# A change to a kernel

A Trainium2 kernel in Tile. Each change is traced through the code before it is run; then its result is given, and at the end why.

## The inputs

From the reference program:

~~~python
D_MODEL = 1024
BATCH = 1
SEQ = 256
DEPTH = 2
CHUNK = 64
HEAD_DIM = 64
QBLOCK = 128
ROPE_THETA = 10000.0
EPS = 1e-6
NEG = -1e30
A_HEADS = 8
IDX_HEADS = 4
IDX_DIM = 64
IDX_TOPK_MAX = 256
B_HEADS = 8
B_PAST_CHUNKS = 8
B_REL_CLIP = 256
C_HEADS = 8
D_HEADS = 8
D_KV_HEADS = 2
D_GROUP = D_HEADS // D_KV_HEADS
D_WINDOW = 128
D_WINDOW_CHUNKS = -(-D_WINDOW // CHUNK)
D_FF = 2816
CONV_WIDTH = 3
N_EVEN = (DEPTH + 1) // 2
N_ODD = DEPTH // 2
EVEN_SPLITS = (A_HEADS * HEAD_DIM, A_HEADS * HEAD_DIM, A_HEADS * HEAD_DIM,
               IDX_HEADS * IDX_DIM, IDX_DIM, IDX_HEADS,
               B_HEADS * HEAD_DIM, B_HEADS * HEAD_DIM, B_HEADS * HEAD_DIM)
ODD_SPLITS = (C_HEADS * HEAD_DIM, C_HEADS * HEAD_DIM, C_HEADS * HEAD_DIM, C_HEADS,
              D_HEADS * HEAD_DIM, D_KV_HEADS * HEAD_DIM, D_KV_HEADS * HEAD_DIM)
EVEN_IN = sum(EVEN_SPLITS)
ODD_IN = sum(ODD_SPLITS)
EVEN_OUT = (A_HEADS + B_HEADS) * HEAD_DIM
DEPTH_2 = 1
CONV_CH = D_MODEL
CONV_K = 31
def setup_inputs(seed=0):
    out = dict(first_inputs(seed))
    for name, value in second_inputs(seed + 1).items():
        if name != "x":
            out[name + "_2"] = value
    return out
def setup_inputs(seed=0):
    import zlib
    import numpy as np
    out = dict(_drawn_inputs(seed))
    spreads = {}
    factors = {'sinks': 8.0,
     'conv_dw_b_2': 8.0,
     'conv_ln_g_2': 3.172,
     'conv_ln_b_2': 26.839,
     'delta_norm_g_2': 3.784,
     'g_pl_2': 23.722,
     'g_pl_proj_2': 9.739,
     'g_ffn_2': 2.715}
    for name, (base, spread) in spreads.items():
        noise = np.random.default_rng([zlib.crc32(name.encode()), seed]).standard_normal(out[name].shape)
        drawn = base * np.exp(spread * noise) if base else spread * noise
        out[name] = jnp.asarray(drawn.astype(out[name].dtype))
    for name, factor in factors.items():
        out[name] = (out[name] * factor).astype(out[name].dtype)
    return out
~~~

## The kernel

This version passes the check below. Parts that the changes do not touch are left out, as marked.

~~~python
from contextlib import ExitStack
import numpy as np
import concourse.bacc as _bacc
import concourse.bass as bass
import concourse.tile as tile
from concourse import mybir
from concourse._compat import with_exitstack
from concourse.bass_utils import run_bass_kernel_spmd
F32 = mybir.dt.float32
FR = mybir.dt.float32r
BF = mybir.dt.bfloat16
I32 = mybir.dt.int32
AF = mybir.ActivationFunctionType
OP = mybir.AluOpType
AX = mybir.AxisListType
PSUM = bass.MemoryType.PSUM
T = 256
D = 1024
DFF = 2816
NEG = -1e30
EPS = 1e-6
LN_EPS = 1e-5
SEQ = """g0 s e g1 k0 k1 h k2 k3 n p0 p1 v0 d0 p2 v1 d1 v2 p3 d2 g2 z0 z1 v3 d3 g3 z2 u0 u1 z3 u2 u3 v4 y0 v5 y1 y2 v6 y3 o
v7 l x0 x1 x2 x3""".split()
NATIVE = ("b0", "a0", "q0", "k0")
XF, XE, XO, XL = 1, 1, 1, 1
XR = 1
P_NAT, P_UP, P_DN, P_OUT, P_ODD = 2, 2, 2, 2, 2
def up_down(up, down):
    s = []
    for i in range(11):
        s += [(up, 0, 8, 256 * i, 256), (up, 0, 8, DFF + 256 * i, 256)]
    for i in range(4):
        s += [(down, k0, nk, 256 * i, 256) for k0, nk in ((0, 8), (8, 7), (15, 7))]
    return s
def weight_spec():
    w8 = lambda n, cols: [(n, 0, 8, c, 256) for c in cols]
    halves = lambda n, k0: [(n, k0, 4, 0, 512), (n, k0, 4, 512, 512)]
    s = [("even_in", 0, 8, 1792, 68)] + w8("even_in", (1536, 1860, 2116, 2372, 2628, 2884, 3140))
    s += w8("even_in", (0, 256, 512, 768, 1024, 1280))
    s += halves("even_out", 4) + halves("even_out", 0)
    s += up_down("up0", "down0")
    s += [("odd_in", 0, 8, 1536, 8)] + w8("odd_in", (1544, 1800, 2056)) + w8("odd_in", range(0, 1536, 256))
    s += halves("odd_out", 4) + halves("odd_out", 0)
    s += up_down("up1", "down1")
    first = {"g": (1024, 0), "k": (3072,), "p": (2048, 4096), "z": (5120,), "x": (6176,), "y": (7200,)}
    for q in SEQ:
        s += w8("in2", [c + 256 * int(q[1]) for c in first.get(q[0], ())])
        if q == "e":
            s += [("in2", 0, 8, 6144, 32)]
        if q == "o":
            s += w8("delta_out", range(0, 1024, 256))
    s += w8("conv_out", range(0, 1024, 256))
    s += w8("o", range(0, 1024, 256))
    u = up_down("up2", "down2")
    s += u[:2] + [("pl_proj", 0, 2, 0, 1024)] + u[2:]
    s += w8("pl_gate", range(0, 1024, 256))
    return s
def columns():
    off, o = {}, 0
    for n, w in (("g_mix0", 8), ("g_mix1", 8), ("g_ffn0", 8), ("g_ffn1", 8), ("g_out", 8), ("g_mix2", 8),
                 ("g_ffn2", 8), ("g_pl", 8), ("cw0", 132), ("cw1", 132), ("cb0", 44), ("cb1", 44),
                 ("dw", 248), ("dwb", 8), ("lng", 8), ("lnb", 8), ("qkvw", 120), ("dng", 1),
                 ("klg", 64), ("klb", 64), ("fb", 8), ("sink", 8), ("alog", 16), ("dtb", 16)):
        off[n] = (o, w)
        o += w
    return off, o
def constants():
    p = np.arange(128)
    c = {}
    c["ident"] = np.eye(128, dtype=np.float32)
    inv = np.float32(1.0) / (np.float32(10000.0) ** (np.arange(0, 64, 2, dtype=np.float32) / np.float32(64)))
    ang = np.arange(T, dtype=np.float32)[:, None] * inv[None, :].astype(np.float32)
    cos, sin = np.cos(ang).astype(np.float32), np.sin(ang).astype(np.float32)
    c["cos"] = np.concatenate([cos, cos], 1).reshape(2, 128, 64).transpose(1, 0, 2).reshape(128, 128)
    c["sin"] = np.concatenate([-sin, sin], 1).reshape(2, 128, 64).transpose(1, 0, 2).reshape(128, 128)
    blocks = ((0, 0), (1, 0), (1, 1))
    chunk = [np.where((k * 128 + p[None, :]) // 64 <= (q * 128 + p[:, None]) // 64, 0.0, NEG) for q, k in blocks]
    win = []
    for q, k in blocks:
        d = (q * 128 + p[:, None]) // 64 - (k * 128 + p[None, :]) // 64
        win.append(np.where((d >= 0) & (d <= 2), 0.0, NEG))
    c["mchunk"] = np.concatenate(chunk, 1)
    c["mwin"] = np.concatenate(win, 1)
    c["mcaus"] = np.where(p[None, :] <= p[:, None], 0.0, NEG)
    c["le"] = (p[:, None] <= p[None, :]) * 1.0
    c["ge"] = (p[:, None] >= p[None, :]) * 1.0
    c["lt"] = (p[:, None] < p[None, :]) * 1.0
    c["gt"] = (p[:, None] > p[None, :]) * 1.0
    c["mf"] = np.where(p[:, None] <= p[None, :], 0.0, NEG)
    c["mb"] = np.where(p[:, None] >= p[None, :], 0.0, NEG)
    lev = []
    a, b = p[:, None] % 64, p[None, :64]
    for e in range(6):
        w = 1 << e
        low = lambda r, c: (r // (2 * w) == c // (2 * w)) & (r // w % 2 == 1) & (c // w % 2 == 0)
        lev += [(a == b) * 1.0 - low(a, b), (a == b) * 1.0 - low(b, a)]
    c["lev"] = np.concatenate(lev, 1)
    return c
CONST_A = ("ident", "cos", "sin", "mcaus", "le", "ge", "lt", "gt", "mf", "mb")
NGAIN = 64
def const_layout():
    c = constants()
    off, o = {}, 0
    for n in CONST_A:
        off[n] = (o, c[n].shape[1])
        o += c[n].shape[1]
    return c, off, o
MMB = 3
WARM = 13
F16 = mybir.dt.float16
WSZ = 8 * 256
class Weights:
    def __init__(self, nc, flat, spec, raw, hi, lo):
        self.nc, self.flat, self.spec = nc, flat, spec
        self.rawp, self.hip, self.lop = raw, hi, lo
        self.i, self.off = 0, 0
        self.extra, self.nraw, self.turn, self.rturn = None, 0, 0, 0
        self.ready = []
    def more(self, pool, n, nraw=0):
        self.extra, self.nraw, self.turn, self.rturn = (pool, n), nraw, 0, 0
    def rings(self):
        if self.extra is None:
            return self.hip, self.lop, {}
        self.turn += 1
        p, n = self.extra
        if (self.turn - 1) % (n + 2) < 2:
            return self.hip, self.lop, {}
        return p, p, {"bufs": n}
    def raw(self, name, t=None):
        n, k0, nk, c0, w = self.spec[self.i]
        assert n == name, (n, name)
        p, kw = self.rawp, {}
        if self.extra is not None and self.nraw:
            self.rturn += 1
            if (self.rturn - 1) % (self.nraw + 2) >= 2:
                p, kw = self.extra[0], {"bufs": self.nraw}
        if t is None:
            t = p.tile([128, WSZ], F32, tag="raw", name=f"raw{self.i}", **kw)
        self.nc.sync.dma_start(t[:, :nk * w], bass.AP(tensor=self.flat.tensor, offset=self.flat.offset + self.off,
                                                      ap=[[nk * w, 128], [1, nk * w]]))
        self.i += 1
        self.off += 128 * nk * w
        return t[:, :nk * w].rearrange("p (k c) -> p k c", k=nk)
    def prepare(self, name, parts=1):
        self.ready.append(self.split(name, parts))
    def split(self, name, parts=1):
        if self.ready:
            return self.ready.pop(0)
        r = self.raw(name)
        nk, w = r.shape[1], r.shape[2]
        hp, lp, kw = self.rings()
        hi = hp.tile([128, WSZ], FR, tag="hi", name=f"hi{self.i}", **kw)[:, :nk * w]
        lo = lp.tile([128, WSZ], FR, tag="lo", name=f"lo{self.i}", **kw)[:, :nk * w]
        hi, lo = (t.rearrange("p (k c) -> p k c", k=nk) for t in (hi, lo))
        n = -(-nk // parts)
        for a in range(0, nk, n):
            b = min(nk, a + n)
            self.nc.scalar.copy(hi[:, a:b], r[:, a:b])
            self.nc.vector.tensor_tensor(lo[:, a:b], r[:, a:b], hi[:, a:b].bitcast(F32), OP.subtract)
        return hi, lo
@with_exitstack
def emit(ctx, tc, A):
    nc = tc.nc
    V, S, PE = nc.vector, nc.scalar, nc.tensor
    pool = lambda name, bufs, **k: ctx.enter_context(tc.tile_pool(name=name, bufs=bufs, **k))
    cp, sp = pool("cp", 1), pool("sp", 1)
    W = Weights(nc, A["wts"], weight_spec(), pool("raw", 2), pool("hi", 2), pool("lo", 2))
    banks = {}
    def phase(stack, name, tags):
        p = stack.enter_context(tc.tile_pool(name=name, bufs=1, space=PSUM))
        banks.clear()
        banks.update({t: (p, t, n) for t, n in tags.items()})
    def bank(tag, name):
        p, tag, n = banks[tag]
        return p.tile([128, 512], F32, tag=tag, name=name, bufs=n)
    poff, npar = columns()
    gain = cp.tile([128, NGAIN], F32, name="gain")
    nc.sync.dma_start(gain, A["gain"])
    h = cp.tile([128, 8, T], F32, name="h")
    for k in range(0, 8, 2):
        nc.sync.dma_start(h[:, k:k + 2], A["xT"][:, k:k + 2])
    hgp = pool("hgp", 1)
    hg = hgp.tile([128, 8, T], F32, tag="hg", name="hg")
    xp = pool("xp", 1)
    new_xs = lambda: xp.tile([128, 8, 512], FR, tag="xs0", name="xs0")
    xs1 = cp.tile([128, 8, 512], FR, name="xs1")
    acc = cp.tile([128, T], F32, name="acc")
    ones = cp.tile([128, 128], F32, name="ones")
    V.memset(ones, 1.0)
    onesm = cp.tile([128, 128], F32, name="onesm")
    V.memset(onesm, 1.0 / D)
    S.activation(acc[:, :1], ones[:, :1], AF.Square)
    _, coff, ncst = const_layout()
    cst = cp.tile([128, ncst], F32, name="cst")
    par = cp.tile([128, npar - NGAIN], F32, name="par")
    C = {n: cst[:, o:o + w] for n, (o, w) in coff.items()}
    Pm = {n: gain[:, o:o + w] if o < NGAIN else par[:, o - NGAIN:o - NGAIN + w] for n, (o, w) in poff.items()}
    ident = C["ident"]
    def mm(out, lhsT, rhs, start=True, stop=True):
        PE.matmul(out, lhsT=lhsT, rhs=rhs, start=start, stop=stop, skip_group_check=True)
    def transpose(out, in_):
        PE.transpose(out, in_, ident)
    def mmA(out, w, xs, m, k0=0, start=True, stop=True, ks=None):
        hi, lo = w
        ks = range(hi.shape[1]) if ks is None else ks
        for n, k in enumerate(ks):
            a, b = hi[:, k, 128 * m:128 * m + 128], lo[:, k, 128 * m:128 * m + 128]
            x = xs(k) if callable(xs) else xs[:, k0 + k]
            mm(out, a, x[:, :T], start and n == 0, False)
            mm(out, a, x[:, T:], False, False)
            mm(out, b, x[:, :T], False, stop and n == len(ks) - 1)
    def mmN(out, raw, x, m):
        n = raw.shape[1]
        for k in range(n):
            mm(out, raw[:, k, 128 * m:128 * m + 128], x[:, k], k == 0, k == n - 1)
    def mmB(out, w, xs, j, c0=0, cn=None):
        hi, lo = w
        nk, cn = hi.shape[1], cn or hi.shape[2]
        for k in range(nk):
            xh, xl = xs[:, k, 128 * j:128 * j + 128], xs[:, k, T + 128 * j:T + 128 * j + 128]
            mm(out, xh, hi[:, k, c0:c0 + cn], k == 0, False)
            mm(out, xh, lo[:, k, c0:c0 + cn], False, False)
            mm(out, xl, hi[:, k, c0:c0 + cn], False, k == nk - 1)
    def split_into(xs_k, src, scale=None):
        if scale is None:
            S.copy(xs_k[:, :T], src)
            V.tensor_tensor(xs_k[:, T:], src, xs_k[:, :T].bitcast(F32), OP.subtract)
        else:
            S.activation(xs_k[:, :T], src, AF.Copy, scale=scale)
            V.scalar_tensor_tensor(xs_k[:, T:], src, scale, xs_k[:, :T].bitcast(F32), OP.mult, OP.subtract)
    def small(n, name, bufs=2):
        return sp.tile([128, n], F32, tag=name, name=name, bufs=bufs)
    def rsqrt(out, m, n):
        t, mh = small(32, "nw_t")[:, :n], small(32, "nw_m")[:, :n]
        V.tensor_scalar(t.bitcast(I32), m.bitcast(I32), 1, None, OP.logical_shift_right)
        V.tensor_scalar(out.bitcast(I32), t.bitcast(I32), -1, 0x5F3759DF, OP.mult, OP.add)
        V.tensor_scalar(mh, m, -0.5, None, OP.mult)
        for _ in range(3):
            V.tensor_tensor(t, out, out, OP.mult)
            V.tensor_tensor(t, t, mh, OP.mult)
            V.scalar_tensor_tensor(out, t, 1.5, out, OP.add, OP.mult)
    def square_acc(k, src, dst, **scale):
        q = dst if k == 0 else sp.tile([128, T], F32, tag="sq", name="sq", bufs=2)
        S.activation(q, src, AF.Square, **scale)
        if k:
            V.tensor_tensor(dst, dst, q, OP.add)
    def mean_cols(a):
        ps = bank("t", "mc")
        for j in range(2):
            mm(ps[:, j:j + 1], a[:, 128 * j:128 * j + 128], onesm[:, 0:1])
        return ps[:, :2]
    def row_bcast(col, name):
        dg = sp.tile([128, T], F32, tag="diag", name="diag", bufs=1)
        for j in range(2):
            V.tensor_scalar(dg[:, 128 * j:128 * j + 128], ident, col[:, j:j + 1], None, OP.mult)
        ps = bank("t", name)
        mm(ps[:, :T], ones, dg)
        return ps[:, :T]
    def rstd_cols(a, eps=EPS):
        m, r = small(2, "rm"), small(2, "rs", 3)
        V.tensor_scalar(m, mean_cols(a), eps, None, OP.add)
        rsqrt(r, m, 2)
        return r
    def rstd_row(r):
        t = sp.tile([128, T], F32, tag="rsb", name="rsb", bufs=2)
        S.copy(t, row_bcast(r, "rb"))
        return t
    def residual(k, ps):
        V.tensor_tensor(h[:, k], h[:, k], ps, OP.add)
        square_acc(k, h[:, k], acc)
    def scaled_xs(rb, keep=False):
        for k in range(8):
            t = hg[:, k] if keep else sp.tile([128, T], F32, tag="xh", name="xh", bufs=2)
            V.tensor_tensor(t, hg[:, k], rb, OP.mult)
            split_into(xs1[:, k], t)
    def pieces_A(name, xs, n, use, parts=None):
        for i in range(n):
            w = W.split(name, parts or P_ODD)
            ps = bank("mm", "mmA")
            for m in range(2):
                mmA(ps[:, T * m:T * m + T], w, xs, m)
            for m in range(2):
                use(2 * i + m, ps[:, T * m:T * m + T])
    def ffn(up, dn, g, conv, beside=None):
        with ExitStack() as st:
            fp = st.enter_context(tc.tile_pool(name=up, bufs=1))
            if XF:
                W.more(fp, XF, XR if conv is not None else 0)
                st.callback(lambda: setattr(W, "extra", None))
            phase(st, up + "p", {"mm": 6, "t": 2})
            def scale(dst, ps):
                V.tensor_tensor(dst.rearrange("p (m t) -> p m t", m=2), ps.rearrange("p (m t) -> p m t", m=2),
                                rb[:, None, :].to_broadcast([128, 2, T]), OP.mult)
            for k in range(8):
                if conv is None:
                    split_into(xs1[:, k], h[:, k], g[:, k:k + 1])
                else:
                    S.activation(hg[:, k], h[:, k], AF.Copy, scale=g[:, k:k + 1])
            rb = rstd_row(rstd_cols(acc))
            hid = fp.tile([128, 22, 512], FR, tag="hid", name="hid")
            for i in range(11):
                src = []
                native = i == 0 and conv is not None
                for q in range(2):
                    ps = bank("mm", "mmU")
                    w = W.raw(up) if native else W.split(up, P_UP)
                    for m in range(2):
                        if native:
                            mmN(ps[:, T * m:T * m + T], w, hg, m)
                        else:
                            mmA(ps[:, T * m:T * m + T], w, xs1, m)
                    src.append(ps)
                if i == 0 and beside is not None:
                    beside()
                if native:
                    scaled_xs(rb)
                if native or conv is None:
                    for q in range(2):
                        t = fp.tile([128, 512], F32, tag=f"cv{q}" if conv is None else "sil", name="uns", bufs=2)
                        scale(t, src[q])
                        src[q] = t
                if conv is not None:
                    cw, cb = conv
                    for q in range(2):
                        a = fp.tile([128, 512], F32, tag=f"cv{q}", name="cv", bufs=2)
# ... lines 327 to 334 left out
                s = fp.tile([128, 512], F32, tag="sil", name="sil", bufs=2)
# ... lines 336 to 341 left out
            for i in range(4):
                ps = bank("mm", "mmD")
                k0 = 0
                for a in range(3):
                    w = W.split(dn, P_DN)
                    for m in range(2):
                        mmA(ps[:, T * m:T * m + T], w, hid, m, k0, a == 0 and m == 0, a == 2)
# ... lines 349 to 351 left out
    QB = ((0, 128), (128, 384))
    def attend(hd, qT, kT, v, logits, ap, y, sink):
# ... lines 354 to 356 left out
        L = logits(hd, ps)
        nm = small(2, "at_nm", 3)
        for j, (a, b) in enumerate(QB):
            V.tensor_reduce(nm[:, j:j + 1], L[:, a:b], AX.X, OP.max, negate=True)
        if sink is not None:
            V.tensor_scalar(nm, nm, sink[1][:, hd:hd + 1], None, OP.min)
        pr = ap.tile([128, 384], F32, tag="at_p", name="at_p", bufs=3)
        sm = small(2, "at_sm", 3)
        for j, (a, b) in enumerate(QB):
            S.activation(pr[:, a:b], L[:, a:b], AF.Exp, bias=nm[:, j:j + 1], accum_out=sm[:, j:j + 1])
        if sink is not None:
            es = small(2, "at_es", 3)
            S.activation(es, nm, AF.Exp, bias=sink[0][:, hd:hd + 1])
# ... lines 370 to 376 left out
        pT = ap.tile([128, 384], F32, tag="at_pT", name="at_pT", bufs=3)
        S.copy(pT, tp[:, :384])
        mm(y, v(0), pT[:, 0:256], True, False)
        mm(y[:, 128:256], v(1), pT[:, 256:384], False, True)
    def attention(qT, kT, vN, logits, ap, ys, k0, kv=lambda hd: hd, sink=None):
        for p in range(4):
            yp = bank("y", "at_y")
            for hd in (2 * p, 2 * p + 1):
                o, c = 64 * (hd % 2), kv(hd)
                attend(hd, qT[o:o + 64, p], kT(hd, o), lambda kb: vN[:, kb, 64 * c:64 * c + 64], logits, ap,
                       yp[o:o + 64, :T], sink)
            split_into(ys[:, k0 + p], yp[:, :T])
    def out_proj(name, ys, first):
        ac = [bank("mm", "mmO") for _ in range(4)]
        dst = lambda m: ac[m // 2][:, T * (m % 2):T * (m % 2) + T]
        for c in range(2):
            w = W.split(name, P_OUT)
            for k in range(4):
                for m in range(4):
                    mmA(dst(4 * c + m), w, ys, m, first, k == 0 and m % 2 == 0, False, ks=[k])
        w = [W.split(name, P_OUT) for _ in range(2)]
        for k in range(2):
            for m in range(8):
                mmA(dst(m), w[m // 4], ys, m % 4, 4 - first, False, False, ks=[k])
        for m in range(8):
            mmA(dst(m), w[m // 4], ys, m % 4, 4 - first, False, True, ks=[2, 3])
            if m % 2:
                residual(m - 1, dst(m - 1))
                residual(m, dst(m))
    def rope(dst, src, nh, ap):
# ... lines 407 to 410 left out
        b = ap.tile([128, 2, 512], F32, tag="rope", name="rope", bufs=1)[:, :, :n]
# ... lines 412 to 419 left out
    def to_feat(dst, src, n):
        for a in range(0, n, 2):
            ps = bank("s", "tf")
            w = min(2, n - a)
            for b in range(w):
                for j in range(2):
                    transpose(ps[:, T * b + 128 * j:T * b + 128 * j + 128], src[:, j, 128 * (a + b):128 * (a + b) + 128])
            S.copy(dst[:, a:a + w], ps[:, :T * w].rearrange("p (a t) -> p a t", a=w))
    def nat(name, xs, *parts):
        w = W.split(name, P_NAT)
        for j in range(2):
            ps = bank("mm", "mmB")
            mmB(ps[:, :w[0].shape[2]], w, xs, j)
            for d, dc, a, n, rr in parts:
                S.activation(d[:, j, dc:dc + n], ps[:, a:a + n], AF.Copy, scale=rr[:, j:j + 1])
    def mask_logits(m, ap):
        def f(hd, ps):
            t = ap.tile([128, 384], F32, tag="at_l", name="at_l", bufs=3)
            V.tensor_tensor(t, ps[:, :384], m, OP.add)
            return t
        return f
# ... lines 441 to 454 left out
    ATT = {"mm": 4, "s": 2, "tr": 1, "y": 1}
    def att_phase(st, name):
        phase(st, name, ATT)
        banks["t"] = banks["s"]
    with ExitStack() as st:
        ap = st.enter_context(tc.tile_pool(name="ev", bufs=1))
        if XE:
            W.more(ap, XE)
            st.callback(lambda: setattr(W, "extra", None))
        att_phase(st, "evp")
        xs0 = new_xs()
        raws = [W.raw("even_in", ap.tile([128, 1024], F32, tag="rope", name="narrow", bufs=1)), W.raw("even_in")]
        nc.sync.dma_start(cst, A["cst"])
        pk, pq = ([t[:, :T], t[:, T:]] for t in (bank("mm", "mmK"), bank("mm", "mmQ")))
        for k in range(8):
            g = Pm["g_mix0"][:, k:k + 1]
            if k % 2:
                S.activation(hg[:, k], h[:, k], AF.Copy, scale=g)
            else:
                V.tensor_scalar(hg[:, k], h[:, k], g, None, OP.mult)
        warm = bank("s", "warm")
        for _ in range(WARM):
            mm(warm[:, :128], ones, ones)
        def idx(ps, raw):
            for k in range(8):
                for j in range(2):
                    mm(ps[j][:, :raw.shape[2]], hg[:, k, 128 * j:128 * j + 128], raw[:, k], k == j == 0, k == 7)
# ... lines 482 to 487 left out
        idx(pq, raws[1])
        W.prepare("even_in", 2)
        r8 = small(2, "r8")
        V.tensor_scalar(r8, r, 0.125, None, OP.mult)
        rb, rb8 = rstd_row(r), ap.tile([128, T], F32, name="rb8")
        V.tensor_scalar(rb8, rb, 0.125, None, OP.mult)
        ki = ap.tile([128, 2, 128], F32, name="ki")
        wi = ap.tile([128, 2, 4], F32, name="wi")
# ... lines 496 to 498 left out
        qin = ap.tile([128, 2, 512], F32, tag="nat", name="qin", bufs=2)[:, :, :256]
# ... lines 500 to 505 left out
        kc = ap.tile([128, 2, 128], F32, name="kc")
# ... lines 507 to 515 left out
        kir = ap.tile([128, 2, 128], F32, name="kir")
        rope(kir[:, :, :64], ki[:, :, :64], 1, ap)
        V.tensor_copy(kir[:, :, 64:], kir[:, :, :64])
        qir = ap.tile([128, 2, 256], F32, name="qir")
        rope(qir, qin, 4, ap)
        qiT = ap.tile([128, 2, T], F32, name="qiT")
        kiT = ap.tile([128, 1, T], F32, name="kiT")
        to_feat(kiT, kir, 1)
        to_feat(qiT, qir, 2)
        sc = ap.tile([128, 384], F32, name="sc")
        nc.sync.dma_start(sc, A["mchunk"])
        so = ap.tile([128, 384], F32, name="so")
        for hd in range(4):
# ... lines 529 to 532 left out
            rl = ap.tile([128, 384], F32, tag="rl", name="rl", bufs=2)
            S.activation(rl, ps[:, :384], AF.Relu)
            for j, (a, b) in enumerate(QB):
                if hd == 0:
                    V.tensor_scalar(so[:, a:b], rl[:, a:b], wi[:, j, hd:hd + 1], None, OP.mult)
                else:
                    V.scalar_tensor_tensor(so[:, a:b], rl[:, a:b], wi[:, j, hd:hd + 1], so[:, a:b], OP.mult, OP.add)
        V.tensor_tensor(sc, sc, so, OP.add)
        qbT = ap.tile([128, 4, T], F32, name="qbT")
        kbT = ap.tile([128, 4, T], F32, name="kbT")
        vb = ap.tile([128, 2, 512], F32, name="vb")
        pieces_A("even_in", xs0, 2, lambda m, ps: V.tensor_tensor(qbT[:, m], ps, rb8, OP.mult))
        pieces_A("even_in", xs0, 2, lambda m, ps: V.tensor_tensor(kbT[:, m], ps, rb, OP.mult))
        for i in range(2):
            nat("even_in", xs0, (vb, 256 * i, 0, 256, r))
        def rel_logits(hd, ps):
            t = ap.tile([128, 384], F32, tag="at_l", name="at_l", bufs=3)
            rb_ = ap.tile([128, 384], F32, tag="relb", name="relb", bufs=2)
            nc.sync.dma_start(rb_, A["relb"][:, hd])
            V.tensor_tensor(t, ps[:, :384], rb_, OP.add)
            return t
        attention(qbT, lambda hd, o: kbT[o:o + 64, hd // 2], vb, rel_logits, ap, xs1, 4)
        mx = ap.tile([128, 2, 8], F32, name="mx8")
        for it in range(8):
# ... lines 557 to 559 left out
        bias = ap.tile([128, 384], F32, name="bias")
        V.tensor_scalar(bias, sc, -2e38, NEG, OP.is_gt, OP.mult)
        qa = ap.tile([128, 2, 512], F32, tag="nat", name="qa", bufs=2)
        ka = ap.tile([128, 2, 512], F32, tag="nat", name="ka", bufs=2)
        qr = ap.tile([128, 2, 512], F32, tag="roped", name="qr")
        kr = ap.tile([128, 2, 512], F32, tag="roped", name="kr")
        qaT = ap.tile([128, 4, T], F32, name="qaT")
        kaT = ap.tile([128, 4, T], F32, name="kaT")
        va = ap.tile([128, 2, 512], F32, name="va")
# ... lines 569 to 576 left out
        for i in range(2):
            nat("even_in", xs0, (va, 256 * i, 0, 256, r))
        attention(qaT, lambda hd, o: kaT[o:o + 64, hd // 2], va, mask_logits(bias, ap), ap, xs1, 0)
        out_proj("even_out", xs1, 4)
    ffn("up0", "down0", Pm["g_ffn0"], (Pm["cw0"], Pm["cb0"]))
    with ExitStack() as st:
        ap = st.enter_context(tc.tile_pool(name="od", bufs=1))
        if XO:
            W.more(ap, XO)
            st.callback(lambda: setattr(W, "extra", None))
        att_phase(st, "odp")
        xs0 = new_xs()
# ... lines 589 to 599 left out
        fc = ap.tile([128, 2, 8], F32, name="fc")
        qd = ap.tile([128, 2, 512], F32, name="qd")
        kd = ap.tile([128, 2, 128], F32, name="kd")
        vd = ap.tile([128, 2, 128], F32, name="vd")
# ... lines 604 to 606 left out
        rb, rb8 = rstd_row(r), ap.tile([128, T], F32, name="rb8")
# ... lines 608 to 610 left out
        qr = ap.tile([128, 2, 512], F32, name="qr")
        kr = ap.tile([128, 2, 128], F32, name="kr")
        kr2 = ap.tile([128, 2, 256], F32, name="kr2")
        qdT = ap.tile([128, 4, T], F32, name="qdT")
        kdT = ap.tile([128, 2, T], F32, name="kdT")
# ... lines 616 to 618 left out
        V.tensor_copy(kr2.rearrange("p j (n e i) -> p (j n) e i", e=2, i=64),
                      kr.rearrange("p j (n i) -> p (j n) i", i=64)[:, :, None, :].to_broadcast([128, 4, 2, 64]))
        to_feat(kdT, kr2, 2)
        nsink = small(8, "nsink", 1)
        V.tensor_scalar(nsink, Pm["sink"], -1.0, None, OP.mult)
        mwin = ap.tile([128, 384], F32, name="mwin")
        nc.sync.dma_start(mwin, A["mwin"])
        attention(qdT, lambda hd, o: kdT[o:o + 64, hd // 4], vd, mask_logits(mwin, ap), ap, xs1, 4,
                  kv=lambda hd: hd // 4, sink=(Pm["sink"], nsink))
        fx = ap.tile([128, 16], F32, name="fx")
        V.tensor_tensor(fx.rearrange("p (j n) -> p j n", j=2), fc,
                        Pm["fb"][:, None, :].to_broadcast([128, 2, 8]), OP.add)
        lf = ap.tile([128, 16], F32, name="lf")
        log1pexp(lf, fx, 16)
        V.tensor_scalar(fx, fx, 0.0, None, OP.min)
        V.tensor_tensor(lf, fx, lf, OP.subtract)
        ps = bank("s", "fq")
        mm(ps[:, 0:8], C["le"], lf[:, 0:8])
        mm(ps[:, 8:16], ones, lf[:, 0:8], True, False)
        mm(ps[:, 8:16], C["le"], lf[:, 8:16], False, True)
        fq = ap.tile([128, 16], F32, name="fq")
        V.tensor_copy(fq, ps[:, :16])
        leo = ap.tile([128, T], F32, name="leo")
        V.tensor_copy(leo[:, :128], C["le"])
        V.tensor_copy(leo[:, 128:], ones)
        fk = ap.tile([128, 8, 384], F32, name="fk")
        for hd in range(8):
            ps = bank("s", "fk")
            mm(ps[:, :T], lf[:, hd:hd + 1].to_broadcast([128, 128]), leo, True, False)
            mm(ps[:, 128:T], lf[:, 8 + hd:9 + hd].to_broadcast([128, 128]), C["le"], False, True)
            V.tensor_tensor(fk[:, hd, 0:128], C["mcaus"], ps[:, :128], OP.subtract)
            S.activation(fk[:, hd, 128:256], ps[:, :128], AF.Copy, scale=-1.0)
            V.tensor_tensor(fk[:, hd, 256:384], C["mcaus"], ps[:, 128:T], OP.subtract)
        qcT = ap.tile([128, 4, T], F32, name="qcT")
        kcT = ap.tile([128, 4, T], F32, name="kcT")
        vc = ap.tile([128, 2, 512], F32, name="vc")
        pieces_A("odd_in", xs0, 2, lambda m, ps: V.tensor_tensor(qcT[:, m], ps, rb8, OP.mult))
        pieces_A("odd_in", xs0, 2, lambda m, ps: V.tensor_tensor(kcT[:, m], ps, rb, OP.mult))
        for i in range(2):
            nat("odd_in", xs0, (vc, 256 * i, 0, 256, r))
        def forget_logits(hd, ps):
            t = ap.tile([128, 384], F32, tag="at_l", name="at_l", bufs=3)
            for j, (a, b) in enumerate(QB):
                V.scalar_tensor_tensor(t[:, a:b], ps[:, a:b], fq[:, 8 * j + hd:8 * j + hd + 1], fk[:, hd, a:b],
                                       OP.add, OP.add)
            return t
        attention(qcT, lambda hd, o: kcT[o:o + 64, hd // 2], vc, forget_logits, ap, xs1, 0)
        out_proj("odd_out", xs1, 4)
    ffn("up1", "down1", Pm["g_ffn1"], (Pm["cw1"], Pm["cb1"]))
    with ExitStack() as st:
        dp = st.enter_context(tc.tile_pool(name="dp", bufs=1))
        phase(st, "dpp", {"mm": MMB, "t": 4 - MMB, "a0": 1, "b0": 1, "a1": 1, "b1": 1})
        lev = dp.tile([128, 6, 128], F16, name="lev")
        nc.sync.dma_start(lev, A["lev"])
        g12 = small(8, "g12", 1)
        V.tensor_tensor(g12, Pm["g_out"], Pm["g_mix2"], OP.mult)
        acc2 = dp.tile([128, T], F32, name="acc2")
        for k in range(8):
            S.activation(hg[:, k], h[:, k], AF.Copy, scale=g12[:, k:k + 1])
            square_acc(k, h[:, k], acc2, scale=Pm["g_out"][:, k:k + 1])
        m2, r12 = small(2, "m2"), small(2, "r12")
        V.tensor_scalar(m2, mean_cols(acc), EPS, EPS, OP.add, OP.mult)
        V.tensor_tensor(m2, m2, mean_cols(acc2), OP.add)
        rsqrt(r12, m2, 2)
        rb12 = rstd_row(r12)
        rb1 = rstd_row(rstd_cols(acc))
        beta = dp.tile([128, 2, 16], F32, name="beta")
        gl = dp.tile([128, 32], F32, name="gl")
        gneg, gsuf = dp.tile([128, 32], F32, name="gneg"), dp.tile([128, 32], F32, name="gsuf")
        scaled = []
        def decays():
            raw = W.raw("in2")
            ab = dp.tile([128, 2, 32], F32, name="ab")
            psab = [bank("mm", "mmK") for _ in range(2)]
            for j in range(2):
                for k in range(8):
                    mm(psab[j][:, :32], hg[:, k, 128 * j:128 * j + 128], raw[:, k], k == 0, k == 7)
            for j in range(2):
                S.activation(ab[:, j], psab[j][:, :32], AF.Copy, scale=1.0 if scaled else r12[:, j:j + 1])
            S.activation(beta, ab[:, :, 16:], AF.Exp, scale=-1.0)
            V.tensor_scalar(beta, beta, 1.0, None, OP.add)
            V.reciprocal(beta, beta)
            gx = dp.tile([128, 32], F32, name="gx")
            V.tensor_tensor(gx.rearrange("p (j n) -> p j n", j=2), ab[:, :, :16],
                            Pm["dtb"][:, None, :].to_broadcast([128, 2, 16]), OP.add)
            ga = small(16, "ga", 1)
            S.activation(ga, Pm["alog"], AF.Exp)
            log1pexp(gl, gx, 32)
            V.tensor_scalar(gx, gx, 0.0, None, OP.max)
            V.tensor_tensor(gl, gl, gx, OP.add)
            gl3 = gl.rearrange("p (j n) -> p j n", j=2)
            V.scalar_tensor_tensor(gl3, gl3, -1.0, ga[:, None, :].to_broadcast([128, 2, 16]), OP.mult, OP.mult)
            ps = bank("t", "gc")
            for d, (inc, exc) in enumerate((("le", "gt"), ("ge", "lt"))):
                for j in range(2):
                    c = 16 * j + 8 * d
                    mm(ps[:, c:c + 8], C[inc], gl[:, c:c + 8])
                    mm(ps[:, 32 + c:40 + c], C[exc], gl[:, c:c + 8])
            V.tensor_scalar(gneg, ps[:, 0:32], -1.0, None, OP.mult)
            V.tensor_copy(gsuf, ps[:, 32:64])
        mbf = dp.tile([128, 3, 128], BF, name="mbf")
        for i, n in enumerate(("ident", "mf", "mb")):
            V.tensor_copy(mbf[:, i], C[n])
        V.tensor_scalar(Pm["dw"], Pm["dw"], 0.5, None, OP.mult)
        id16 = dp.tile([128, 128], F16, name="id16")
        V.tensor_copy(id16, ident)
        qT = dp.tile([128, 8, T], F32, name="qT")
        kT = dp.tile([128, 8, T], F32, name="kT")
        vN = dp.tile([128, 8, T], F32, name="vN")
        oT = qT
        cv = dp.tile([128, 8, T], F32, name="cv")
        one1 = ones[:, 0:1]
        qe, ke = dp.tile([128, 16], F32, name="qe"), dp.tile([128, 16], F32, name="ke")
        oss = dp.tile([128, 16], F32, name="oss")
        kn = dp.tile([128, 16], F32, name="kn")
        yd1 = dp.tile([128, 4, 512], FR, name="yd1")
        dwh = Pm["dw"]
        dls = ExitStack()
        dl = dls.enter_context(tc.tile_pool(name="dl", bufs=1))
        def decay(hd):
            e = dl.tile([128, 768], F32, tag=f"E{hd % 2}", name="E", bufs=2)
            for d in range(2):
                tri = C["le"] if d == 0 else C["ge"]
                col = [16 * j + 8 * d + hd for j in range(2)]
                row = [gl[:, c:c + 1].to_broadcast([128, 128]) for c in col]
                ps = bank("t", "ge")
                blocks = ((0, 1, gsuf), (0, 0, gneg), (1, 1, gneg)) if d == 0 else \
                    ((0, 0, gneg), (1, 1, gneg), (1, 0, gsuf))
                for b, (s, c, bias) in enumerate(blocks):
# ... lines 748 to 751 left out
                for b, (s, c, bias) in enumerate(blocks):
                    S.activation(e[:, 384 * d + 128 * b:384 * d + 128 * b + 128], ps[:, 128 * b:128 * b + 128], AF.Exp,
                                 bias=bias[:, col[s]:col[s] + 1])
            return e
        def proj(key):
            native = key in NATIVE
            w = W.raw("in2") if native else W.split("in2", 2)
            ps = bank("mm", "mmA")
            for m in range(2):
                if native:
                    mmN(ps[:, T * m:T * m + T], w, hg, m)
                else:
                    mmA(ps[:, T * m:T * m + T], w, xs1, m)
            return ps
        def qkv_piece(i, t, fin):
            ps = proj("qkv"[t] + str(i))
            if not scaled:
                u = dp.tile([128, 512], F32, tag="sg", name="qu")
                rows(u, ps)
                ps = u
            for m in range(2):
# ... lines 773 to 775 left out
                y = dp.tile([128, T], F32, tag="qy", name="qy", bufs=2)
# ... lines 777 to 782 left out
        def sums(dst, i, to, a, b):
            ps = []
            def f(m, y):
                S.activation(dst[:, 2 * i + m], y, AF.Silu)
                q = sp.tile([128, T], F32, tag="sq", name="sq", bufs=2)
                S.activation(q, dst[:, 2 * i + m], AF.Square)
                if m == 0:
                    ps.append(bank("t", "ss"))
                for j in range(2):
                    mm(ps[0][:, 2 * j + m:2 * j + m + 1], q[:, 128 * j:128 * j + 128], one1)
                if m == 1:
                    V.tensor_scalar(to[:, 4 * i:4 * i + 4], ps[0][:, :4], a, b, OP.mult, OP.add)
            return f
        def value(i):
            def f(m, y):
                v = dp.tile([128, T], F32, tag="vt", name="vt", bufs=2)
                S.activation(v, y, AF.Silu)
                ps = bank("t", "vtr")
                for j in range(2):
                    transpose(ps[:, 128 * j:128 * j + 128], v[:, 128 * j:128 * j + 128])
                for j in range(2):
                    c = 4 * i + 2 * j + m
                    S.activation(vN[:, 2 * i + m, 128 * j:128 * j + 128], ps[:, 128 * j:128 * j + 128], AF.Copy,
                                 scale=kn[:, c:c + 1])
            return f
        def norms():
            kr = dp.tile([128, 16], F32, name="kr")
            rsqrt(kr, ke, 16)
            bk, n, x, y = (dp.tile([128, 32], F32, name=f"ln_{c}") for c in "bnxy")
# ... lines 812 to 835 left out
        def r4(t):
            return t.rearrange("p (d a b) -> p d a b", d=2, a=2)
        def lv(L):
            return lev[:, L].rearrange("p (d b) -> p d b", d=2)[:, :, None, :].to_broadcast([128, 2, 2, 64])
# ... lines 840 to 842 left out
        invs = [dl.tile([128, 512], BF, name=f"inv{n}") for n in range(4)]
        for t in invs:
            V.memset(t, 0.0)
        def inverse(hd, u16, out):
            m = hd % 2
            turn = [0]
            def nxt(name):
                turn[0] += 1
                return bank(("a", "b")[turn[0] % 2] + str(m), name)
            def at(t, b, q):
                return t[half[q], 64 * b:64 * b + 64]
            X = XT = None
            for L in range(6):
                ps = nxt("ivp")
                for b, q in blocks64:
                    mm(at(ps, b, q), u16[half[q], 128 * b + 64 * q:128 * b + 64 * q + 64],
                       id16[half[q], half[q]] if X is None else at(X, b, q))
                Z = dl.tile([128, 256], F16, tag=f"Z{m}", name="Z", bufs=2)
                V.tensor_tensor(r4(Z), r4(ps[:, :256]), lv(L), OP.mult)
                if L == 0:
                    X = Z
                else:
# ... lines 865 to 867 left out
                    X = dl.tile([128, 256], F16, tag=f"X{m}", name="X", bufs=2)
                    S.copy(X, px[:, :256])
                py = nxt("ivy")
                for b, q in blocks64:
                    mm(at(py, b, q), at(Z, b, q), id16[half[q], half[q]] if XT is None else at(XT, b, q))
                if L < 5:
                    XT = dl.tile([128, 256], F16, tag=f"XT{m}", name="XT", bufs=2)
# ... lines 875 to 879 left out
            P = dl.tile([128, 256], BF, tag=f"P{m}", name="P", bufs=1)
# ... lines 881 to 893 left out
        def delta(hd, e):
# ... lines 895 to 899 left out
            U = dl.tile([128, 768], F32, tag=f"U{m}", name="U", bufs=1)
# ... lines 901 to 908 left out
            u16 = dl.tile([128, 512], F16, tag=f"u16{m}", name="u16", bufs=1)
            S.copy(u16, Ud)
            XT = invs[hd % 4]
            inverse(hd, u16, XT)
            vh = vN[:, hd]
            ws = dl.tile([128, 512], F32, tag=f"ws{m}", name="ws", bufs=1)
            def solve(dst, rhs, blk):
                r16 = dl.tile([128, T], BF, tag=f"r16{m}", name="r16", bufs=1)
                S.copy(r16, rhs)
                acc = bank(f"a{m}", "sv")
                for it in range(3):
# ... lines 920 to 927 left out
                    r16 = dl.tile([128, T], BF, tag=f"r16{m}", name="r16", bufs=1)
# ... lines 929 to 933 left out
            rf = dl.tile([128, T], F32, tag=f"rf{m}", name="rf", bufs=1)
# ... lines 935 to 941 left out
            q = sp.tile([128, T], F32, tag="sq", name="sq", bufs=2)
# ... lines 943 to 949 left out
        cpad = xp.tile([128, 8, T + 30], F32, tag="xs0", name="cpad")
        V.memset(cpad[:, :, 0:15], 0.0)
        V.memset(cpad[:, :, T + 15:], 0.0)
        def rows(dst, ps):
            V.tensor_tensor(dst.rearrange("p (m t) -> p m t", m=2), ps.rearrange("p (m t) -> p m t", m=2),
                            rb12[:, None, :].to_broadcast([128, 2, T]), OP.mult)
        def glu(i):
            pb = proj(f"b{i}")
            sg = dp.tile([128, 512], F32, tag="sg", name="sg")
            if not scaled:
                rows(sg, pb)
            S.activation(sg, pb if scaled else sg, AF.Tanh, scale=0.5)
            if f"t{i}" in SEQ:
                scale_input()
# ... lines 964 to 966 left out
            if scaled:
                V.scalar_tensor_tensor(out, s3, 1.0, p3, OP.add, OP.mult)
            else:
                V.scalar_tensor_tensor(s3, s3, 1.0, rb12[:, None, :].to_broadcast([128, 2, T]), OP.add, OP.mult)
                V.tensor_tensor(out, s3, p3, OP.mult)
        def scale_input():
            scaled_xs(rb12, True)
            scaled.append(1)
        def conv31(k):
            cw = dwh[:, 31 * k:31 * k + 31]
            S.activation(cv[:, k], cpad[:, k, 15:15 + T], AF.Identity, scale=cw[:, 15:16], bias=Pm["dwb"][:, k:k + 1])
            for t in range(31):
                if t != 15:
                    V.scalar_tensor_tensor(cv[:, k], cpad[:, k, t:t + T], cw[:, t:t + 1], cv[:, k], OP.mult, OP.add)
        def conv31_pe(k):
            cw = dwh[:, 31 * k:31 * k + 31]
            wh = dp.tile([128, 31], FR, tag="cwh", name="cwh")
            wl = dp.tile([128, 31], F32, tag="cwl", name="cwl")
            S.copy(wh, cw)
            V.tensor_tensor(wl, cw, wh.bitcast(F32), OP.subtract)
            cs = dp.tile([128, 2, T + 30], FR, tag="ccs", name="ccs")
# ... lines 988 to 990 left out
            for t in range(31):
                dg = dp.tile([128, 2, 128], FR, tag="cdg", name="cdg", bufs=2)
# ... lines 993 to 998 left out
        def keys(i):
            qkv_piece(i, 1, sums(kT, i, ke, 1.0, EPS))
        def projections(i):
            E[i] = [decay(2 * i + m) for m in range(2)]
            qkv_piece(i, 0, sums(qT, i, qe, EPS * 128, EPS * EPS * 128))
            qkv_piece(i, 2, value(i))
        zs, tb, E = kT, vN, {}
        def gate(i, dst, func, scale):
            w = W.split("in2", 2)
            ps = bank("mm", "mmA")
            for m in range(2):
                mmA(ps[:, T * m:T * m + T], w, xs1, m)
            for m in range(2):
                S.activation(dst[:, 2 * i + m], ps[:, T * m:T * m + T], func, scale=scale)
        yds = {}
        def yd(hd):
            if not yds:
                yds[0], yds[1] = hgp.tile([128, 4, 512], FR, tag="hg", name="yd0"), yd1
            return yds[hd // 4][:, hd % 4]
        def o_norm(i):
            s = slice(4 * i, 4 * i + 4)
            om, oms = small(4, "om"), small(4, "oms")
            V.scalar_tensor_tensor(om, oss[:, s], 1.0 / 128, qe[:, s], OP.mult, OP.add)
            rsqrt(oms, om, 4)
            for m in range(2):
                t = zs[:, 2 * i + m]
                V.tensor_tensor(t, oT[:, 2 * i + m], t, OP.mult)
                V.tensor_tensor(t, row_bcast(oms[:, m:m + 3:2], "orb"), t, OP.mult)
                split_into(yd(2 * i + m), t)
        def o_branch():
            def gate_delta(m, ps):
                V.scalar_tensor_tensor(tb[:, m], tb[:, m], 1.0, ps, OP.add, OP.mult)
            pieces_A("delta_out", yd, 4, gate_delta, 2)
            return hgp.tile([128, 8, T], F32, tag="hg", name="tg")
        def conv_norm():
# ... lines 1034 to 1036 left out
            mu = sp.tile([128, T], F32, tag="xh2", name="mu", bufs=2)
# ... lines 1038 to 1043 left out
            for k in range(8):
                t = sp.tile([128, T], F32, tag="xh", name="xh", bufs=2)
                V.scalar_tensor_tensor(t, cv[:, k], Pm["lng"][:, k:k + 1], lrb, OP.mult, OP.mult)
                t2 = sp.tile([128, T], F32, tag="xh2", name="xh2", bufs=2)
# ... lines 1048 to 1050 left out
        for q in SEQ:
            i = int(q[1:] or 0)
            if q[0] == "g":
                glu(i)
# ... lines 1055 to 1087 left out
        yos = st.enter_context(tc.tile_pool(name="dq", bufs=1)).tile([128, 8, 512], FR, name="yos")
        def gate_conv(m, ps):
            V.scalar_tensor_tensor(tg[:, m], tg[:, m], 1.0, ps, OP.add, OP.mult)
            V.tensor_tensor(tg[:, m], tg[:, m], tb[:, m], OP.add)
            split_into(yos[:, m], tg[:, m], 0.5)
        pieces_A("conv_out", ycs, 4, gate_conv, 2)
        pieces_A("o", yos, 4, residual)
    with ExitStack() as st:
        dp = st.enter_context(tc.tile_pool(name="fin", bufs=1))
        pl = dp.tile([128, 2, D], F32, name="pl")
        def project():
            buf = xp.tile([128, 2048], F32, tag="xs0", name="buf")
            pT = buf[:, 0:512].rearrange("p (k t) -> p k t", k=2)
            gpl, junk = buf[:, 512:1536], buf[:, 1536:2048]
            pxs = dp.tile([128, 2, 512], FR, name="pxs")
            nc.sync.dma_start(pT, A["pT"])
            nc.sync.dma_start(gpl, A["g_plp"])
            for k in range(2):
                split_into(pxs[:, k], pT[:, k])
            w = W.split("pl_proj")
            for j in range(2):
                sq2 = small(2, "plsq")
# ... lines 1110 to 1122 left out
        dp = st.enter_context(tc.tile_pool(name="fin2", bufs=1))
        if XL:
            W.more(dp, XL)
        gfin = dp.tile([128, D], F32, name="gfin")
# ... lines 1127 to 1133 left out
        xo, xg = dp.tile([128, 2, D], F32, name="xo"), dp.tile([128, 2, D], F32, name="xg")
        fs = [small(4, f"fs{j}", 1) for j in range(2)]
        for i in range(4):
            w = W.split("pl_gate", P_UP)
            c = slice(256 * i, 256 * i + 256)
            for j in range(2):
                ps = bank("mm", "mmF")
                mmB(ps[:, :256], w, xs0, j)
                t = dp.tile([128, 256], F32, tag="fsg", name="fsg", bufs=2)
# ... lines 1143 to 1148 left out
                junk = dp.tile([128, 256], F32, tag="junk", name="junk", bufs=2)
# ... lines 1150 to 1159 left out
def host(x, norm_mix_g, norm_ffn_g, norm_out_g, even_w_in, even_w_out, idx_k_ln_g, idx_k_ln_b, rel_bias, odd_w_in,
# ... lines 1161 to 1169 left out
    wts = np.concatenate([
        mats[n][128 * k0:128 * (k0 + nk), c0:c0 + w].reshape(nk, 128, w).transpose(1, 0, 2).ravel()
        for n, k0, nk, c0, w in weight_spec()])
    feat = lambda a: np.asarray(a).reshape(-1, 128).T
    taps = lambda a: np.asarray(a).T.reshape(-1, 128, a.shape[0]).transpose(1, 0, 2).reshape(128, -1)
    rep = lambda a: np.broadcast_to(np.asarray(a).reshape(1, -1), (128, np.asarray(a).size))
    par = {"g_mix0": feat(norm_mix_g[0]), "g_mix1": feat(norm_mix_g[1]), "g_ffn0": feat(norm_ffn_g[0]),
           "g_ffn1": feat(norm_ffn_g[1]), "g_out": feat(norm_out_g), "g_mix2": feat(g_mix_2[0]),
# ... lines 1178 to 1186 left out
    cd, coff, _ = const_layout()
# ... lines 1188 to 1190 left out
    for b, (q, k) in enumerate(((0, 0), (1, 0), (1, 1))):
        qq, kk = q * 128 + p[:, None], k * 128 + p[None, :]
        ok = kk // 64 <= qq // 64
        relb[:, :, 128 * b:128 * b + 128] = np.where(ok[:, None, :], rb[:, qq - kk + 256].transpose(1, 0, 2), NEG)
    c = lambda a: np.ascontiguousarray(a, np.float32)
    tok = lambda a: c(np.asarray(a).reshape(T, -1, 128).transpose(2, 1, 0))
    return {"wts": wts, "gain": c(pa[:, :NGAIN]), "par": c(pa[:, NGAIN:]), "cst": c(np.concatenate([cd[k] for k in CONST_A], 1)), "mchunk": c(cd["mchunk"]), "mwin": c(cd["mwin"]),
            "lev": cd["lev"].astype(np.float16).reshape(128, 6, 128), "relb": relb, "xT": tok(x[0]), "pT": tok(p_2[0, 0]),
            "g_plp": c(rep(g_pl_proj_2[0])), "g_fin": c(rep(g_final_2))}
def kernel(x, norm_mix_g, norm_ffn_g, norm_out_g, even_w_in, even_w_out, idx_k_ln_g, idx_k_ln_b, rel_bias, odd_w_in,
# ... lines 1201 to 1206 left out
    A = {n: nc.dram_tensor(f"in_{n}_dram", a.shape, mybir.dt.from_np(a.dtype), kind="ExternalInput").ap()
         for n, a in ins.items()}
    A["out"] = nc.dram_tensor("out_0_dram", (T, D), F32, kind="ExternalOutput").ap()
# ... lines 1210 to 1214 left out
~~~

## The check

Each version is built for the chip and then run in the instruction-level simulator with its race detector on. The run must end, and the outputs must be finite and agree with the reference within bounds. A version can fail by a data race, a semaphore race, a deadlock, NaN or inf, wrong values, a read of memory that it has not written, or a refusal by the build. The simulator fills memory that was never written with NaN and refuses most reads of bytes that still belong to an earlier tile. Tile gives a tile its slot at its first write; tiles of one tag take their slots in the order in which the code first writes them, while other ready work may be reordered; a deadlock over slots is found when the kernel is built.

## Change 1, to the kernel above

~~~diff
--- before.py
+++ after.py
@@ -23,6 +23,7 @@
 SEQ = """g0 s e g1 k0 k1 h k2 k3 n p0 p1 v0 d0 p2 v1 d1 v2 p3 d2 g2 z0 z1 v3 d3 g3 z2 u0 u1 z3 u2 u3 v4 y0 v5 y1 y2 v6 y3 o
 v7 l x0 x1 x2 x3""".split()
 NATIVE = ("b0", "a0", "q0", "k0")
+PREP = ("b1", "a1")
 XF, XE, XO, XL = 1, 1, 1, 1
 XR = 1
 P_NAT, P_UP, P_DN, P_OUT, P_ODD = 2, 2, 2, 2, 2
@@ -43,9 +44,15 @@
     s += [("odd_in", 0, 8, 1536, 8)] + w8("odd_in", (1544, 1800, 2056)) + w8("odd_in", range(0, 1536, 256))
     s += halves("odd_out", 4) + halves("odd_out", 0)
     s += up_down("up1", "down1")
-    first = {"g": (1024, 0), "k": (3072,), "p": (2048, 4096), "z": (5120,), "x": (6176,), "y": (7200,)}
+    first = {"g": "ba", "k": "k", "p": "qv", "z": "z", "x": "x", "y": "y"}
+    col = {"a": 0, "b": 1024, "q": 2048, "k": 3072, "v": 4096, "z": 5120, "x": 6176, "y": 7200}
+    piece = lambda key: w8("in2", [col[key[0]] + 256 * int(key[1])])
+    for key in PREP:
+        s += piece(key)
     for q in SEQ:
-        s += w8("in2", [c + 256 * int(q[1]) for c in first.get(q[0], ())])
+        for c in first.get(q[0], ""):
+            if c + q[1] not in PREP:
+                s += piece(c + q[1])
         if q == "e":
             s += [("in2", 0, 8, 6144, 32)]
         if q == "o":
@@ -676,6 +683,8 @@
         for k in range(8):
             S.activation(hg[:, k], h[:, k], AF.Copy, scale=g12[:, k:k + 1])
             square_acc(k, h[:, k], acc2, scale=Pm["g_out"][:, k:k + 1])
+        for _ in PREP:
+            W.prepare("in2", 2)
         m2, r12 = small(2, "m2"), small(2, "r12")
         V.tensor_scalar(m2, mean_cols(acc), EPS, EPS, OP.add, OP.mult)
         V.tensor_tensor(m2, m2, mean_cols(acc2), OP.add)
~~~

### Trace

1. The diff, in order.
   - `PREP = ("b1", "a1")` is a new name: two GLU pieces to be loaded early.
   - `weight_spec`: the in2 entries for `PREP` move to the front of the in2 run; the loop over `SEQ` then emits every other piece. The flat DRAM array `wts` follows, since `host` builds it from `weight_spec()`.
   - `emit`, delta phase: after the `square_acc` loop, `for _ in PREP: W.prepare("in2", 2)`. This touches `W.i`, `W.off`, `W.ready`, the `raw`, `hi` and `lo` tags (two slots each) and the ACT and DVE queues. No bank or semaphore is named.

2. Order of the new spec. `SEQ` begins `g0 s e g1 k0 k1`. The old run was b0 (col 1024), a0 (0), narrow (6144, width 32), b1 (1280), a1 (256), k0 (3072), k1. The new run is b1, a1, b0, a0, narrow, k0, k1. For `g0`, `first` gives "ba", so b0 then a0. For `g1` both keys are in `PREP` and are skipped. For `p0`, "qv" gives q0 (2048) and v0 (4096), as before. `z`, `x` and `y` columns equal the old ones. Inside the function `s += piece(key)` extends with a list, and `w8` is in scope. Columns agree throughout, and the host concatenates in the same order, so data and spec match.

3. Do the names check the order? `raw` does `assert n == name, (n, name)`, and every entry here is called "in2". The assertion cannot tell b1 from b0 or from the narrow piece. The order of calls alone pairs the entries.

4. State of `W` on reaching the new loop. `ready` must be empty: the earlier `W.prepare("even_in", 2)` is one call, and the splits that follow pop its entry. Any unmatched entry would have shifted the passing kernel. `extra` is None, since `ffn` registers a callback that clears it when its stack closes. So `rings()` gives `hip`, `lop`.

5. First trip of the loop. `prepare` runs `self.ready.append(self.split(name, parts))`. The argument is evaluated first. In `split`, `if self.ready:` is false, so `r = self.raw("in2")` takes the first in2 entry, b1: nk 8, w 256, 128 * 2048 floats of `off`. Tiles `hi` and `lo` are written in two parts of four k. `ready` becomes [b1].

6. Second trip. The argument `self.split("in2", 2)` is evaluated while `ready` is [b1]. `if self.ready: return self.ready.pop(0)` fires: b1 comes off the list, and `append` puts it straight back. Nothing is loaded, `self.i` and `self.off` do not move. After the loop `ready` is [b1], not [b1, a1]. Question: does anything else load a1 under its own key? `prepare` has no other path to `raw`, so no.

7. Consumption from here, with the next spec entry a1.
   - `glu(0)`: `proj("b0")`. `"b0" in NATIVE`, so `w = W.raw("in2")`. `raw` does not look at `ready`; it takes the entry a1. Shape [128, 8, 256], so `mmN` builds, with the wrong weights.
   - The a0 projection is in a left-out line of `glu`. `"a0"` is in `NATIVE`, so through `proj` it would take the entry b0. Same shape again.
   - `e`: `decays()` runs `raw = W.raw("in2")`. The dispatch is left out, but `decays` is the printed reader sized for the 32-wide piece. It takes the entry a0, 256 wide.

8. The matmul in `decays`: `mm(psab[j][:, :32], hg[:, k, 128 * j:128 * j + 128], raw[:, k], k == 0, k == 7)`. In the passing version `raw[:, k]` is [128, 32] and the output [128, 32]. Now the moving operand is [128, 256] while the output names 32 columns. A matmul yields `lhsT.T @ rhs`, that is [128, 256]; the operands do not agree. A builder that checks the shapes stops here, at k = 0, j = 0.

9. If that were let through: `g1`. `proj("b1")` is not native, so `W.split("in2", 2)` pops the prepared b1, which is right. `proj("a1")` finds `ready` empty and reads the next entry, the narrow piece with w = 32. `hi` is [128, 8, 32]. `mmA` then slices `hi[:, k, 128 * m:128 * m + 128]`: for m = 0 that is 0:128 of a 32-wide axis, for m = 1 it is 128:256, wholly outside it. Either the slice is refused or it is empty; no valid stationary operand of 128 columns comes out. That is a second place where construction should stop.

10. After that the list realigns. Real loads up to a1: one in the loop, b0, a0, narrow and a1 readers, five in all, for five entries. k0 then reads k0. So nothing trips the name assertion at "delta_out", and the number of loads equals the spec. Only the shapes betray the shift, plus wrong numbers in b0 and a0.

11. Space and slots, for the remaining risk. No new tag or tile size is added. One prepared pair sits in one of the two `hi` and two `lo` slots until `g1`; the readers in between, b0, a0 and `decays`, use `raw` only, whose tiles are freed by their own readers. No cycle over slots appears. The `raw` tile of b1 is released once the four ACT and DVE part-instructions have read it.

12. Engine legality of the moved work: `scalar.copy` into a float32r SBUF tile and a vector subtract in SBUF are the instructions `split` always emits. Tile orders them by their tiles, so no race follows from the earlier point of issue.

13. Weighing. The fault is certain on every schedule, as it arises while the Python builds the instruction list: the second `prepare` recycles the first entry. The first visible effect is a 256-column moving operand for a 32-column output in `decays`, followed by 128-column slices of a 32-wide weight piece. Wrong values in `glu(0)` would come only if both were accepted. The Trainium skill does not say how the builder words a shape mismatch, which leaves a small chance for wrong values or an out-of-bounds access. The forecast is a refusal by the build.

Verdict before the run: the build refuses it (chance of passing: 2 in 100).

### Result

The version was refused by the build.

~~~text
AssertionError: matmul output free dimension mismatch: expected 256 (rhs free dimension), but got 32
  line 1220, in kernel: emit(tc, A)
  line 1067, in emit: decays()
  line 704, in decays: mm(psab[j][:, :32], hg[:, k, 128 * j:128 * j + 128], raw[:, k], k == 0, k == 7)
  line 208, in mm: PE.matmul(out, lhsT=lhsT, rhs=rhs, start=start, stop=stop, skip_group_check=True)
~~~

## Trying a fix

Steps 6 to 8 found it: the second `W.prepare("in2", 2)` recycled b1, so `decays` read a0. The message's 256 is that piece's width and its 32 the width of `psab[j][:, :32]`. `prepare` must load afresh while `ready` holds an entry, keeping the order b1, a1.

~~~diff
--- before.py
+++ after.py
@@ -151,5 +151,6 @@
         return t[:, :nk * w].rearrange("p (k c) -> p k c", k=nk)
     def prepare(self, name, parts=1):
-        self.ready.append(self.split(name, parts))
+        held, self.ready = self.ready, []
+        self.ready = held + [self.split(name, parts)]
     def split(self, name, parts=1):
         if self.ready:
~~~

Each `prepare` now hides the held entries from `split`, so b1 and a1 are both loaded; b0, a0 and the narrow piece then meet their own readers, and `g1` pops b1 and a1 in order. The new risk is that both `hi` and both `lo` slots stay held until `g1`. The readers before it use only `raw`, whose slots are freed without them, so no cycle over slots is expected. The single `even_in` prepare behaves as before. Chance of passing: 93 in 100.

The patched version passed the check.

The pass confirms that with `prepare` setting `ready` aside, two prepared pieces load and reach their readers, and that both `hi` and both `lo` slots can stay held until `g1`; the patched version was not run on a chip. That the readers before `g1` use only `raw` rested partly on left-out lines of `glu` and of the dispatch over `SEQ`. The patch cures the fault and gives up nothing of the change. The pop in `split` is another place to mend: a loader without it could serve `prepare`.

## Why change 1 failed

The deciding rule comes from the code of `prepare` and `split`: a call meant to load ahead must not pass through the branch `if self.ready: return self.ready.pop(0)`, which serves readers. Before the change the code was protected because the one printed call, `W.prepare("even_in", 2)`, found `ready` empty. The assertion `n == name` gives no protection within one weight matrix, as every entry read here is named "in2".

On a chip. The build refuses this version, so no program exists and nothing reaches a chip.

The trace in hindsight. Step 6 decided it, and steps 7 and 8 carried the shift to the call that the message names. The result settles the doubt in step 8 about whether the builder compares the widths, and shows that `decays` is called from the left-out dispatch. It does not show that `glu(0)` comes first, since a1 is also 256 wide; that order, which step 7 assumed, rests on `weight_spec`, where the narrow entry follows b0 and a0 in the passing kernel. The a0 read also rested on left-out lines of `glu`. The 32-wide slices of step 9 were never reached; in the patched version `ready` holds b1 and a1 for `g1`, so that fault is absent. Its pass bears out step 11 for slots with two prepared pairs held, where that step had counted one.

To carry over. When a prefetch helper that has only been called on an empty queue is called several times in a row, run the second call by hand: check that the enqueue path loads a new entry and cannot take back the one already queued, above all where all entries share one name.
